# A change to a kernel

A Trainium2 kernel in raw Bass. Each change is traced through the code before it is run; then its result is given, and at the end why.

## The inputs

From the reference program:

~~~python
D_MODEL = 1024
BATCH = 1
SEQ = 256
DEPTH = 1
CTX_LEN = 256
GRID_W = 64
HEAD_DIM = 64
GQA_HEADS = 8
GQA_KV_HEADS = 2
GQA_GROUP = GQA_HEADS // GQA_KV_HEADS
DIFF_HEADS = 4
DIFF_V_DIM = 2 * HEAD_DIM
MIX_WIDTH = GQA_HEADS * HEAD_DIM + DIFF_HEADS * DIFF_V_DIM
A_Q_COLS = GQA_HEADS * HEAD_DIM
A_KV_COLS = GQA_KV_HEADS * HEAD_DIM
B_QK_COLS = DIFF_HEADS * 2 * HEAD_DIM
B_V_COLS = DIFF_HEADS * DIFF_V_DIM
QKV_COLS = A_Q_COLS + 2 * A_KV_COLS + 2 * B_QK_COLS + B_V_COLS
Q_BLOCK = 128
ROPE_THETA = 10000.0
N_EXPERTS = 32
TOP_K = 4
D_FF = D_MODEL
SWIGLU_ALPHA = 1.702
SWIGLU_LIMIT = 7.0
EXPERT_BLOCK = 128
N_MOD = 6
EPS = 1e-6
DEPTH_2 = 2
N_MIXERS = 2
N_RET = (DEPTH_2 + 1) // 2
N_S5 = DEPTH_2 // 2
RET_HEADS = 4
RET_DK = D_MODEL // RET_HEADS
RET_DV = 2 * RET_DK
RET_QK = RET_HEADS * RET_DK
RET_V = RET_HEADS * RET_DV
RET_PROJ = 2 * RET_QK + 2 * RET_V
RET_CHUNK = 128
ROPE_BASE = 10000.0
S5_GROUP = 16
S5_GROUPS = D_MODEL // S5_GROUP
S5_STATE = 64
def setup_inputs(seed=0):
    out = dict(first_inputs(seed))
    for name, value in second_inputs(seed + 1).items():
        if name != "x":
            out[name + "_2"] = value
    return out
def setup_inputs(seed=0):
    import zlib
    import numpy as np
    out = dict(_drawn_inputs(seed))
    spreads = {}
    factors = {'g_attn': 3.538,
     'gqa_q_norm': 8.0,
     'gqa_k_norm': 8.0,
     'b_router': 3.978,
     'b_in': 8.0,
     'b_out': 8.0,
     's5_lam_re_2': 64.0,
     's5_log_dt_2': 16.211,
     's5_b_re_2': 25.743,
     's5_b_im_2': 24.979,
     's5_c_re_2': 23.706,
     's5_c_im_2': 28.024,
     'ffn_conv_b_2': 5.172,
     'final_norm_g_2': 7.944,
     'diff_subln': 3.825,
     's5_lam_im_2': 5.839}
    for name, (base, spread) in spreads.items():
        noise = np.random.default_rng([zlib.crc32(name.encode()), seed]).standard_normal(out[name].shape)
        drawn = base * np.exp(spread * noise) if base else spread * noise
        out[name] = __import__('jax').numpy.asarray(drawn.astype(out[name].dtype))
    for name, factor in factors.items():
        out[name] = (out[name] * factor).astype(out[name].dtype)
    return out
~~~

## The kernel

This version passes the check below. Parts that the changes do not touch are left out, as marked.

~~~python
from contextlib import ExitStack
import numpy as np
import concourse.bass as bass
from concourse import mybir
F32 = mybir.dt.float32
I32 = mybir.dt.int32
U32 = mybir.dt.uint32
ALU = mybir.AluOpType
ACT = mybir.ActivationFunctionType
AX_X = mybir.AxisListType.X
P = 128
T = 256
TT = T // P
D = 1024
KD = D // P
HD = 64
EPS = 1e-6
N_KEYS = 512
# ... lines 19 to 23 left out
E = 32
# ... lines 25 to 27 left out
PAIRS = E // 2
MAX_JOBS = T * TOP_K // CAP
UP_TILES = 2
# ... lines 31 to 42 left out
LAG = 4
# ... lines 44 to 53 left out
RING = 6
SLAB = 4096
BANK = 512
ARENA = 17040
# ... lines 58 to 72 left out
for _name, _width in (
    ("ident", P), ("ones", P), ("eps", 1), ("pick", 8), ("head_ones", P), ("rope_perm", P), ("rope_cos", T),
    ("rope_sin", T), ("before", P), ("slots", (BLOCKS + 1) * CAP), ("experts", E),
# ... lines 76 to 82 left out
def constants():
    c = np.zeros((P, N_CONST), np.float32)
    def put(name, a):
        at, width = CONST[name]
# ... lines 87 to 106 left out
    put("experts", np.broadcast_to(np.arange(E), (P, E)))
# ... lines 108 to 112 left out
    put("eps", np.full((P, 1), EPS))
# ... lines 114 to 125 left out
MOD_NUMBER = {key: n for n, key in enumerate(MOD_KEYS)}
# ... lines 127 to 151 left out
def plan():
# ... lines 153 to 156 left out
        turn.update(among=banks, next=0)
# ... lines 158 to 170 left out
    for key in MOD_KEYS[:4]:
# ... lines 172 to 183 left out
    for t in range(STEPS):
        for group in ended:
            chunk(("cols", group))
        for key in ATT_SLABS[t]:
            slab(key, 0)
        ended = groups_ending(ATT_SLABS[t])
        if t % 2:
            chunk(("oa", t // 2) if t < 8 else ("ob", (t - 8) // 2))
# ... lines 192 to 195 left out
    chunk(("norm", 2), ("router", 0), ("htok", 0), ("htok", 1), ("htok", 2), ("htok", 3), ("pos", 0),
# ... lines 197 to 229 left out
    chunk(*(("s5y", part) for part in range(S5_PARTS)))
    for s in range(4):
        slab(("glu", s), 2)
    ffn(1)
    chunk(("norm", 8))
# ... lines 235 to 249 stand in the diff
            for n in range(4):
                held.append((queue.pop(0)[0], SLABS[("s5in", 1)] + (2 if n < 2 else 4)))
        if key == ("glu", 2):
            queue = held + queue
        at, freed[key] = queue.pop(0)
        loads[at] += 1
        slot[key], full[key] = at, 16 * loads[at]
        queue.append((at, key))
    return slot, full, freed, [at for at, _ in held]
SLOT, FULL, FREED, HELD = places()
class Steps:
    def __init__(self, eng, sem, base=0):
        self.eng, self.sem, self.base, self.n = eng, sem, base, 0
# ... lines 263 to 268 left out
def transformer_blocks_kernel(nc, small, const, xT, cT, pos, w_ada, w_qkv, w_o, w_router, w_in,
# ... lines 270 to 272 left out
    with ctx:
        def sb(name, shape, dt=F32):
            return ctx.enter_context(nc.sbuf_tensor(name, shape, dt))
        def sem(name):
            return ctx.enter_context(nc.semaphore(name))
        ring = sb("ring", [P, RING, SLAB])
# ... lines 279 to 281 left out
        sq = sb("sq", [P, KD, T])
# ... lines 283 to 290 left out
        arena = sb("arena", [P, ARENA])
        psum = ctx.enter_context(nc.psum_tensor("psum", [P, 8, BANK], F32))
# ... lines 293 to 298 left out
        def flat(ap):
            return ap.rearrange("p a b -> p (a b)")
        class Carve:
            def __init__(self, at=0):
                self.at = at
            def __call__(self, *shape):
                n = int(np.prod(shape))
                a = arena[:, self.at:self.at + n]
# ... lines 307 to 313 left out
        cut = Carve()
# ... lines 315 to 318 left out
        rope_t = cut(2, BANK)
# ... lines 320 to 329 left out
        cut = Carve()
        h_moe = cut(KD, T)
        h_tok = cut(TT, D)
        y_moe = cut(KD, T)
        x_e = cut(KD, P)
        h_cat = cut(4, BANK)
# ... lines 336 to 338 left out
        y_slot = cut(D)
        g_slot = cut(T)
        sel = cut(TT, P)
        gsel = cut(TT, P)
# ... lines 343 to 347 left out
        w_rt = arena[:, ARENA - KD * E:].rearrange("p (a b) -> p a b", b=E)
        b_out_sb = cut(D)
        logits = cut(TT, E)
        top = cut(TT, 8)
        top_i = cut(TT, 8)
        top_f = cut(TT, 8)
        top_e = cut(TT, 8)
        onehot = [rstd[:, n, :].rearrange("p (t r e) -> p t r e", t=TT, r=TOP_K) for n in range(2)]
        mask = cut(TT, E)
        gate = cut(TT, E)
        slot_of = cut(TT, E)
        gates_t = cut(T)
# ... lines 360 to 365 stand in the diff
        rq = cut(8, T)
        rk = cut(8, T)
        rv = cut(TT, 2048)
        rg = cut(16, T)
        cos2 = cut(T)
        sin2 = cut(T)
        rot = cut(2, 2 * T)
        rs = flat(sq[:, 4:6, :])
# ... lines 374 to 376 left out
        cut = Carve(after_h2)
# ... lines 378 to 381 left out
        cut = Carve(after_val)
# ... lines 383 to 386 left out
        state_1 = flat(b_turned.rearrange("p c u i -> p c (u i)")).rearrange("p (c u t) -> p c u t", c=2, t=S5_CHUNKS)
        b_powers = [a.rearrange("p (c u n) -> p c u n", c=2, n=P) for a in (flat(s5_k), ring[:, HELD[2], :])]
        inputs5 = flat(cos_t)
        b_in5 = inputs5[:, 0:1024].rearrange("p (a b c) -> p a b c", a=2, b=8)
        c_in5 = inputs5[:, 1024:2048].rearrange("p (a b c) -> p a b c", a=2, b=S5_PAIRS)
        c_f = [flat(sin_t)[:, 1024 * n:1024 * n + 1024].rearrange("p (a b c) -> p a b c", a=2, b=S5_PAIRS)
               for n in range(2)]
        cut = Carve(after_h2)
# ... lines 395 to 399 left out
        u_lag = flat(u5).rearrange("p (u t) -> p u t", t=S5_CHUNKS)
        y_lag = flat(gl).rearrange("p (u t) -> p u t", t=S5_CHUNKS)
        held = [ring[:, at, :] for at in HELD]
        assert HELD[1] == HELD[0] + 1 and HELD[3] == HELD[2] + 1
        s5_g = flat(ring[:, HELD[0]:HELD[0] + 2, :]).rearrange("p (u c n) -> p u c n", u=S5_PAIRS, c=2)
        s5_c_pow = flat(ring[:, HELD[2]:HELD[2] + 2, :]).rearrange("p (u c n) -> p u c n", u=S5_PAIRS, c=2)
        at = CONST["rope_perm"][0]
# ... lines 407 to 410 left out
        tab_t, tab_u = spare[:, 0:BANK], spare[:, BANK:2 * BANK]
# ... lines 412 to 414 left out
        decay_t = flat(sq[:]).rearrange("p (u t) -> p u t", t=S5_CHUNKS)
# ... lines 416 to 435 left out
        ring_full = [sem(f"ring_full{i}") for i in range(RING)]
# ... lines 437 to 465 left out
        lam_sum = sem("lam_sum")
        top_ready = sem("top_ready")
        top_exp = sem("top_exp")
        mask_ready = sem("mask_ready")
        slots_ready = sem("slots_ready")
# ... lines 471 to 476 stand in the diff
        sin_ready = sem("sin_ready")
        ret_tanh = sem("ret_tanh")
        ret_gate = sem("ret_gate")
        ret_qk = sem("ret_qk")
        ret_s = sem("ret_s")
# ... lines 482 to 522 left out
        class ExpertSems:
            def __init__(self):
                self.product_ready = sem("product_ready")
                self.rows_done = sem("rows_done")
# ... lines 527 to 539 left out
        moe = ExpertSems()
        x_moe = sem("x_after_experts")
        again_full = [sem(f"ring_full_again{j}") for j in range(6)]
        def cols(w, n0, n1):
            return w[:, n0:n1].rearrange("(k p) n -> p k n", p=P)
        def source(key):
            kind, s = (key, 0) if isinstance(key, str) else (key[0], key[-1])
            if kind == "ada":
                return cols(w_ada, BANK * s, BANK * s + BANK)
            if kind == "ada2":
                return cols(w_ada2[key[1]], BANK * s, BANK * s + BANK)
            if kind in QKV_COLS:
                return cols(w_qkv, *QKV_COLS[kind])
            if kind in ("wo0", "wo1"):
                n = int(kind[2])
                return cols(w_o, BANK * n, BANK * n + BANK)
            if kind in ("rq", "rk", "rv", "rg"):
                n = {"rq": 0, "rk": 2, "rv": 4, "rg": 8}[kind] + s
                return cols(w_ret, BANK * n, BANK * n + BANK)
            if kind == "rout":
                return w_rout[s]
            if kind == "up":
                return cols(w_up[key[1]], BANK * s, BANK * s + BANK)
            if kind == "down":
                return w_down[key[1], s]
            if kind == "s5in":
                return cols(w_s5in, BANK * s, BANK * s + BANK)
            assert kind == "glu"
            return cols(w_glu, BANK * s, BANK * s + BANK)
        QKV_COLS = {"qa": (0, 512), "kva": (512, 768), "qb": (768, 1280), "kb": (1280, 1792),
                    "vb": (1792, 2304)}
        def in_ring(slot, src):
            a, b = src.shape[1], src.shape[2]
            return ring[:, slot, 0:a * b].rearrange("p (a b) -> p a b", b=b)
        def in_rows(slot, k_tiles):
            return ring[:, slot, :].rearrange("p (a b) -> p a b", a=k_tiles)
        def slab(key):
            return in_ring(SLOT[key], source(key))
# ... lines 578 to 585 left out
        def read_ready(eng, key):
            eng.wait_ge(acc_ready, CHUNK[key] + 1)
# ... lines 588 to 592 left out
        def slab_left(eng, key):
            if key in MOD_NUMBER:
                eng.wait_ge(rows_used, MOD_NUMBER[key] + 1)
            elif key in EARLY_KEYS:
                eng.wait_ge(rout_ready, key[1] + 1)
            else:
                eng.wait_ge(acc_ready, SLABS[key])
# ... lines 600 to 610 left out
        QK_RSTD = [flat(rstd[:, 0:2, :]), flat(rstd[:, 2:4, :]), flat(sq[:, 6:8, :])]
        X_READY = {2: 1, 3: 2, 5: 3, 6: 4, 7: 5, 8: 6}
        NORMS = {
            0: (ctx_x, h_all[:, :, 0:T], 0, mod[:, 0:8, 1]),
            1: (x, h_all[:, :, T:N_KEYS], 1, mod[:, 0:8, 0]),
            2: (x, h_moe, 2, mod[:, 24:32, 0]),
# ... lines 617 to 637 left out
            return (rows if group < 6 else rows2)[:, group % 2, :]
        block = ctx.enter_context(nc.Block())
        @block.sync
        def _(sp):
            at_decay = CONST["decay"][0]
            sp.dma_start(smalls[:, 0:SMALL_FIRST], small[:, 0:SMALL_FIRST]).then_inc(small_in, 16)
            sp.dma_start(x[:], xT.rearrange("(k p) t -> p k t", p=P)).then_inc(x_in, 16)
# ... lines 645 to 651 stand in the diff
                return w[:, k_tiles * s:k_tiles * s + k_tiles, :]
            for n, key in enumerate(SLAB_KEYS[:SLABS_1]):
                if n >= RING:
                    slab_left(sp, SLAB_KEYS[n - RING])
                load(n, source(key))
                if n == 3:
                    sp.dma_start(smalls[:, SMALL_FIRST:], small[:, SMALL_FIRST:]).then_inc(small_rest_in, 16)
                if n == 5:
                    sp.dma_start(consts[:, CONST_FIRST:at_decay], const[:, CONST_FIRST:at_decay]
# ... lines 661 to 672 stand in the diff
                        sp.wait_ge(moe.product_ready, i * 6 - 2)
                    elif j < 4:
                        sp.wait_ge(moe.rows_done, i * 4)
                    elif j < 6:
# ... lines 677 to 683 stand in the diff
                if j < 2:
                    sp.wait_ge(moe.product_ready, 6 * PAIRS - 2)
                elif j < 4:
                    sp.wait_ge(moe.rows_done, 4 * PAIRS)
                else:
                    sp.wait_ge(moe.product_ready, 6 * PAIRS)
            def job_left(n, j):
                if j in (3, 5):
                    sp.wait_ge(moe.product_ready, n * 6 + (6 * PAIRS - 6 + j + 1))
                else:
                    sp.wait_ge(moe.rows_done, n * 4 + (4 * PAIRS - 4 + (j + 1 if j < 3 else 4)))
            with sp.If(n_jobs > 0):
                with sp.Fori(0, n_jobs) as i:
                    job = sp.value_load(jobs[0:1, bass.ds(i, 1)], min_val=0, max_val=(BLOCKS - 1) * E)
                    for j in range(6):
# ... lines 699 to 705 stand in the diff
                    job_left(n_jobs, n)
                elif isinstance(FREED[key], int):
                    sp.wait_ge(acc_ready, FREED[key])
                else:
                    slab_left(sp, FREED[key])
                load(SLOT[key], source(key))
            for n in range(4):
                sp.wait_ge(act_g, 2 * n + 2)
                sp.dma_start(outT.rearrange("(k p) t -> p k t", p=P)[:, 2 * n:2 * n + 2, :],
                             x[:, 2 * n:2 * n + 2, :]).then_inc(stored, 16)
            sp.wait_ge(stored, 64)
        @block.tensor
        def _(pe):
            order = {"next": 0, "loop": False}
# ... lines 720 to 727 left out
            def arrived(key):
                pe.wait_ge(ring_full[SLOT[key]], FULL[key])
            def features(key, rhs, per_chunk, k_tiles=KD, m_tiles=4, first=None):
                arrived(key)
                w = slab(key)
                for m in range(m_tiles):
# ... lines 734 to 736 left out
                    width = BANK // per_chunk
                    for k in range(k_tiles):
# ... lines 739 to 742 left out
                        ins = nc.tensor.matmul(bank(c)[:, at:at + n], w[:, k, m * P:m * P + P], r,
                                               start=(k == 0), stop=(k == k_tiles - 1))
# ... lines 745 to 754 left out
            def norm(i):
                begin(("norm", i))
                for k in range(KD):
                    pe.wait_ge(squares_ready, squares(i, k))
                    ins = nc.tensor.matmul(half(("norm", i), 0), con("ones"), sq[:, k, :],
# ... lines 760 to 808 left out
            for i in range(3):
                pe.wait_ge(qk_square, 1 if i < 2 else 2)
                nc.tensor.matmul(psum[:, 4 + i, :], con("head_ones"), flat(sq[:, 2 * i:2 * i + 2, :]),
# ... lines 812 to 814 left out
            for t in range(KEY_TILES):
# ... lines 816 to 820 left out
                for i in ROPES_AFTER[t]:
# ... lines 822 to 828 left out
                    src = flat(q_all[:, 2 * i:2 * i + 2, :]) if i < 4 else k_all[:, i - 4, T:N_KEYS]
                    end(nc.tensor.matmul(bank(("rope", i))[:, 0:src.shape[-1]], con("rope_perm"), src,
# ... lines 831 to 865 left out
            def values_b(j):
                key = ("ob", j)
# ... lines 868 to 912 left out
            for i in range(2):
                pe.wait_ge(qk_square, 3 + i)
                nc.tensor.matmul(psum[:, 4 + i, :], con("ones"), flat(sq[:, 2 * i:2 * i + 2, :]),
# ... lines 916 to 926 left out
            for t in range(TT):
                for k in range(KD):
                    if t == 0:
                        pe.wait_ge(h_ready, H_BASE[2] + k + 1)
                    ins = nc.tensor.matmul(bank(("router", 0))[:, t * E:t * E + E],
                                           h_moe[:, k, t * P:t * P + P], w_rt[:, k, :],
                                           start=(k == 0), stop=(k == KD - 1))
            end(ins)
            for c in range(4):
                begin(("htok", c))
                for m in range(4):
                    k = 4 * (c % 2) + m
                    ins = nc.tensor.transpose(bank(("htok", c))[:, m * P:m * P + P],
                                              h_moe[:, k, (c // 2) * P:(c // 2) * P + P], con("ident"))
# ... lines 941 to 944 left out
            nc.tensor.matmul(b[:, 0:E], con("before"), mask[:, 0, :], start=True, stop=True)
            nc.tensor.matmul(b[:, E:2 * E], con("ones"), mask[:, 0, :], start=True, stop=False)
            nc.tensor.matmul(b[:, E:2 * E], con("before"), mask[:, 1, :], start=False, stop=True)
# ... lines 948 to 951 left out
            for t in range(TT):
# ... lines 953 to 955 left out
            for c in range(4):
                copied(pe, ("htok", c))
            copied(pe, ("pos", 0))
            def gather(s, halves, n):
                width = CAP * halves
                pe.wait_ge(s.sel_ready, n)
                for c in range(2):
                    for m in range(4):
                        k = 4 * c + m
                        for t in range(TT):
                            ins = nc.tensor.matmul(psum[:, c, m * P:m * P + width],
                                                   h_tok[:, t, k * P:k * P + P], sel[:, t, 0:width],
                                                   start=(t == 0), stop=(t == TT - 1))
                    ins.then_inc(s.gather_ready, 1)
            def scatter(s, at, free_at):
                for c in range(4):
                    pe.wait_ge(s.x_free[c % 2], free_at + c // 2)
                    for m in range(2):
                        k = 2 * c + m
                        ins = nc.tensor.matmul(psum[:, 6 + c % 2, m * T:m * T + T],
# ... lines 976 to 982 stand in the diff
                        full(halves * j + e)
                    last = j - j0 == n_slabs - 1
                    order = [(kk, p) for kk in range(k_tiles) for p in banks]
                    if last or halves == 1:
                        order.sort(key=lambda t: t[1])
# ... lines 988 to 998 stand in the diff
                    if not last:
                        ins.then_inc(s.rows_done, 1)
                def up(j):
                    rows(j, x_e, UP_TILES, 4, (0, 1, 2, 3), 0)
                def down(j):
                    rows(j, lin, DOWN_TILES, 2, (4, 5), 4)
                def turn_h(c):
                    pe.wait_ge(s.h_copied, i * 4 + (c + 1))
                    pe.wait_ge(s.x_free[c % 2], i * 4 + (c // 2 + 1))
                    for m in range(4):
                        out, of = psum[:, 6 + c % 2, m * P:m * P + width], h_cat[:, c, m * P:m * P + P]
                        if halves == 2:
# ... lines 1011 to 1019 left out
                gather(s, halves, i + 2)
                pe.wait_ge(s.y_copied, i * 2 + 2)
                scatter(s, 4, i * 4 + 3)
                for t in range(TT):
# ... lines 1024 to 1031 left out
                scatter(s, 0, n * 4 + 1)
            gather(moe, 2, 1)
            pe.wait_ge(bout_in, 16)
            copied(pe, ("gates", 0))
            for k in range(KD):
                ins = nc.tensor.matmul(psum[:, 4 + k // 2, T * (k % 2):T * (k % 2) + T],
# ... lines 1038 to 1054 stand in the diff
                pe.wait_ge(squares_ready, squares(3, k))
                nc.tensor.matmul(half(("norm", 3), 0), con("ones"), sq[:, k, :], start=(k == 0), stop=(k == KD - 1))
                ins = nc.tensor.matmul(psum[:, 4, 0:T], g_square[:, k:k + 1].to_broadcast([P, P]), sq[:, k, :],
                                       start=(k == 0), stop=(k == KD - 1))
            end(ins)
            for s in range(2):
# ... lines 1061 to 1063 left out
            for s in range(4):
                arrived(("rv", s))
                tokens(("rv", s), lambda k, t: h2[:, k, t * P:t * P + P], TT, BANK)
# ... lines 1067 to 1076 left out
            for step in RET_STEPS:
# ... lines 1078 to 1089 left out
                if kind == "rs":
                    for m in range(TT):
# ... lines 1092 to 1094 left out
                elif kind == "ro":
                    c = step[2]
                    if c == 0:
                        pe.wait_ge(ret_s, h + 1)
                        if h == 0:
                            for s in range(4):
                                for t in range(TT):
                                    copied(pe, (("rv", s), t))
                    for m in range(2):
                        for t in range(TT):
# ... lines 1105 to 1113 left out
                else:
                    pe.wait_ge(ret_sq, h + 1)
                    for k in range(4):
                        ins = nc.tensor.matmul(half(step, 0), con("ones"), sq[:, k, :],
# ... lines 1118 to 1123 left out
            for s in range(EARLY_ROUT, 4):
                features(("rout", s), lambda k: rg[:, k, :], 2, k_tiles=16, m_tiles=2)
# ... lines 1126 to 1134 left out
            def turn_g(part):
                pe.wait_ge(s5_b_powers, part // 2 + 1)
                pe.wait_ge(s5_g_copied, part)
                for u in range(PART):
                    for c in range(2):
                        at = (2 * u + c) * P
                        ins = nc.tensor.transpose(flat(psum[:, 4:8, :])[:, at:at + P],
# ... lines 1142 to 1153 left out
            def ffn(layer):
# ... lines 1155 to 1162 left out
                for s in range(8):
                    if layer == 0 and s == 6:
                        sum_k()
                    features(("down", layer, s), lambda k: val[:, k, :], 1, k_tiles=KF, m_tiles=1,
# ... lines 1167 to 1169 left out
            def chunk_inputs(part):
# ... lines 1171 to 1176 left out
                for u in range(PART):
                    for c in range(2):
                        at = (PART * c + u) * S5_CHUNKS
                        ins = nc.tensor.matmul(flat(psum[:, b:b + 2, :])[:, at:at + S5_CHUNKS],
# ... lines 1181 to 1248 left out
        def _(act):
            own = Steps(act, act_step)
            def norm(i):
                src = NORMS[i][0]
                if i == 1:
                    act.wait_ge(x_in, 16)
                elif i == 0:
                    act.wait_ge(ctx_in, 16)
                    read_ready(act, ("norm", 1))
                if i < 2:
                    nc.scalar.activation(sq[:], src[:], ACT.Square).then_inc(squares_ready, 1)
                    return
                for n in range(4):
# ... lines 1262 to 1267 left out
                    nc.scalar.activation(sq[:, 2 * n:2 * n + 2, :], src[:, 2 * n:2 * n + 2, :], ACT.Square
# ... lines 1269 to 1271 left out
            def guesses(pairs, n, signal):
                for out, src in pairs:
                    own.mark(nc.scalar.activation(out, src, ACT.Ln, scale=1.0 / n, bias=con("eps")))
# ... lines 1275 to 1277 left out
            def guess(key, out, width, n, signal):
                read_ready(act, key)
                guesses([(out, bank(key)[:, 0:width])], n, signal)
            def apply(i):
                guess(("norm", i), rstd[:, 0, :], T, D, guess_ready)
# ... lines 1283 to 1320 left out
            def copy(key, out, width=BANK, scale=1.0):
                read_ready(act, key)
                src = bank(key)[:, 0:width]
                if len(out.shape) == 3:
                    src = src.rearrange("p (a b) -> p a b", b=out.shape[2])
# ... lines 1326 to 1331 left out
            nc.scalar.activation(sq[:, 0:4, :], q_all[:, 0:4, :], ACT.Square).then_inc(qk_square, 1)
            nc.scalar.activation(flat(sq[:, 4:6, :]), k_all[:, 0, :], ACT.Square).then_inc(qk_square, 1)
# ... lines 1334 to 1349 left out
            def copy_turned(t, a):
# ... lines 1351 to 1358 left out
                src = psum[:, 6 + n % 2, :].rearrange("p (k t) -> p k t", t=P)
                nc.scalar.activation(turned_at(t, a)[:, :, b * P:b * P + P], src, ACT.Copy).then_inc(pt_ready, 1)
# ... lines 1361 to 1393 left out
            def copy_bank(s, out, src, signal):
                nc.scalar.activation(out, src, ACT.Copy).then_inc(signal, 1)
# ... lines 1396 to 1401 left out
            def experts(s, halves, i):
                width = CAP * halves
                for c in range(4):
                    act.wait_ge(s.product_ready, i * 6 + (c + 1))
                    copy_bank(s, h_cat[:, c, :], psum[:, c, :], s.h_copied)
                act.wait_ge(s.glu_ready, i + 1)
                nc.scalar.activation(tanh_e[:, :, 0:width], glu[:, :, 0:width], ACT.Tanh, scale=ALPHA / 2
                                     ).then_inc(s.tanh_ready, 1)
                gathered(s, halves, i * 2 + 2)
                act.wait_ge(s.gates_turned, i + 1)
                copy_bank(s, g_slot, psum[:, 2, 0:T], s.gates_copied)
                for c in range(2):
                    act.wait_ge(s.product_ready, i * 6 + (4 + c + 1))
                    copy_bank(s, y_slot[:, BANK * c:BANK * c + BANK], psum[:, 4 + c, :], s.y_copied)
# ... lines 1416 to 1423 left out
            act.wait_ge(moe.x_copied, n_jobs * 2 + (2 * PAIRS + 2))
# ... lines 1425 to 1458 left out
            for step in RET_STEPS:
# ... lines 1460 to 1468 left out
                elif kind == "rmean":
# ... lines 1470 to 1472 left out
                    nc.scalar.activation(sq[:, 0:4, :], ro[:], ACT.Square).then_inc(ret_sq, 1)
# ... lines 1474 to 1482 left out
            def copy_k():
                act.wait_ge(s5_zeroed, 1)
                act.wait_ge(s5_k_summed, 1)
                for q in range(4):
                    src = flat(psum[32 * q:32 * q + 32, 4:6, :]).rearrange("p (j n) -> p j n", n=P)
# ... lines 1488 to 1538 left out
            for part in range(S5_PARTS):
                key = (("s5in", part // 2), part % 2)
                read_ready(act, key)
                src = two(bank(key)).rearrange("p m (t a) -> p m t a", a=LAG)
# ... lines 1543 to 1585 left out
        def _(dve):
            own = Steps(dve, dve_step)
            V = nc.vector
            def refine(src, y, v, t, n, guess_sem, count):
# ... lines 1590 to 1595 left out
            def norm(i):
                src, out, row, _ = NORMS[i]
# ... lines 1598 to 1613 left out
            def modulation(group):
# ... lines 1615 to 1617 left out
                if group < 3:
                    src = bank(key)[:, 0:32].rearrange("p (m s c) -> p s m c", s=4, c=2)
# ... lines 1620 to 1622 left out
                else:
                    layer = group // 3 - 1
                    src = bank(key)[:, 0:32].rearrange("p (m n) -> p n m", n=8)[:, 0:4, :]
# ... lines 1626 to 1648 left out
            for i, y in enumerate(QK_RSTD):
                dve.wait_ge(qknorm_ready, i + 1)
                own.link(refine(psum[:, 4 + i, :], y, rope_t[:, 0, :], rope_t[:, 1, :], HD, qk_guess, i + 1))
                src = flat(q_all[:, 2 * i:2 * i + 2, :]) if i < 2 else k_all[:, 0, :]
                V.scalar_tensor_tensor(out=src, in0=src, scalar=sml("g_q" if i < 2 else "g_k"), in1=y,
                                       op0=ALU.mult, op1=ALU.mult).then_inc(q_normed, 1)
            dve.wait_ge(q_normed, 3)
            for n_done, i in enumerate(i for after in ROPES_AFTER for i in after):
                key = ("rope", i)
                read_ready(dve, key)
# ... lines 1659 to 1724 left out
            def add_to_x(key, m0, gate_col, n=2, last=None):
                read_ready(dve, key)
# ... lines 1727 to 1738 left out
            for n, key in enumerate(keys):
# ... lines 1740 to 1744 left out
            read_ready(dve, key)
            read_done(V.tensor_tensor(logits, bank(key)[:, 0:TT * E].rearrange("p (a b) -> p a b", b=E),
                                      over_tiles(sml("b_router"), TT), ALU.add), key)
            copied(dve, key)
            for t in range(TT):
# ... lines 1750 to 1752 left out
            V.tensor_tensor(top_e[:, :, 0:TOP_K], top[:, :, 0:TOP_K],
                            top[:, :, 0:1].to_broadcast([P, TT, TOP_K]), ALU.subtract).then_inc(top_ready, 1)
            shape = [P, TT, TOP_K, E]
# ... lines 1756 to 1759 left out
            own.link(V.tensor_tensor(onehot[0], con("experts").unsqueeze(1).unsqueeze(1).to_broadcast(shape),
# ... lines 1761 to 1765 left out
            own.link(V.tensor_tensor(top_e[:, :, 0:TOP_K], top_e[:, :, 0:TOP_K],
                                     gate_sum[:, 2:4].unsqueeze(2).to_broadcast([P, TT, TOP_K]), ALU.mult))
# ... lines 1768 to 1770 left out
            read_ready(dve, key)
# ... lines 1772 to 1784 left out
            def select(s, halves, experts_of, b):
                for h in range(halves):
                    for t in range(TT):
# ... lines 1788 to 1795 left out
            def experts(s, halves, i, experts_of, b, next_experts, next_b):
                width = CAP * halves
                step = Steps(dve, s.step, i * 9)
                dve.wait_ge(s.rows_done, i * 4 + 1)
                for h in range(2):
                    e = one(experts_of[h % halves])
                    for t in range(TT):
                        step.mark(V.tensor_scalar(gsel[:, t, CAP * h:CAP * h + CAP], block_slots(b),
                                                  slot_of[:, t, e], gate[:, t, e], ALU.is_equal, ALU.mult))
                for h in range(2):
                    ins = V.tensor_copy(bias[:, h, :], sml("b_in").rearrange("p (e k) -> p e k", k=16)
                                        [:, one(experts_of[h % halves]), :].rearrange("p a k -> p (a k)"))
                    step.mark(ins)
                dve.wait_ge(s.step, step.base + step.n)
                select(s, halves, next_experts, next_b)
                for c in range(4):
                    dve.wait_ge(s.x_ready, i * 8 + (c + 1))
                    dst = (glu if c < 2 else lin)[:, 4 * (c % 2):4 * (c % 2) + 4, 0:width]
                    src = psum[:, 6 + c % 2, :].rearrange("p (a b) -> p a b", b=P)[:, :, 0:width]
                    bb = bias[:, 0:halves, 4 * c:4 * c + 4].rearrange("p e k -> p k e")
                    V.tensor_tensor(dst.rearrange("p k (e n) -> p k e n", n=CAP),
                                    src.rearrange("p k (e n) -> p k e n", n=CAP),
                                    bb.unsqueeze(3).to_broadcast([P, 4, halves, CAP]), ALU.add
                                    ).then_inc(s.x_free[c % 2], 1)
                    if c % 2 == 0:
                        continue
                    for bank_free in s.x_free:
                        dve.wait_ge(bank_free, i * 4 + (c // 2 + 2))
                    if c == 1:
                        V.tensor_scalar(glu[:, :, 0:width], glu[:, :, 0:width], LIMIT, None, ALU.min
                                        ).then_inc(s.glu_ready, 1)
                t_e, g_e, l_e = tanh_e[:, :, 0:width], glu[:, :, 0:width], lin[:, :, 0:width]
                step.link(V.tensor_scalar(l_e, l_e, LIMIT, -LIMIT, ALU.min, ALU.max))
                step.link(V.tensor_scalar(l_e, l_e, 0.5, 0.5, ALU.mult, ALU.add))
                dve.wait_ge(s.tanh_ready, i + 1)
                step.link(V.scalar_tensor_tensor(out=t_e, in0=t_e, scalar=1.0, in1=g_e, op0=ALU.add, op1=ALU.mult))
                V.tensor_tensor(l_e, l_e, t_e, ALU.mult).then_inc(s.act_ready, 1)
                add_scattered(s, i * 8 + 4)
                assert step.n == 9
# ... lines 1835 to 1854 left out
            select(moe, 2, (0, 1), 0)
            own.link(V.memset(y_slot, 0.0))
            own.link(V.memset(g_slot, 0.0))
            for c in range(2):
                dve.sem_inc(moe.y_copied, 1)
            for c in range(4):
                dve.wait_ge(bout_ready, c + 1)
                V.tensor_copy(y_moe[:, 2 * c:2 * c + 2, :], two(psum[:, 4 + c, :])).then_inc(bout_read, 1)
# ... lines 1863 to 1868 stand in the diff
            n_flags = (BLOCKS - 1) * E
            own.link(V.tensor_tensor_scan(out=cum, data0=con("ones")[:, 0:n_flags], data1=flat(flags), initial=0.0,
                                          op0=ALU.mult, op1=ALU.add))
            n_list = MAX_JOBS + 2
            cmp = flat(h_moe)[:, 0:n_list * n_flags].rearrange("p (a b) -> p a b", b=n_flags)
            own.link(V.tensor_tensor(cmp, over_tiles(cum, n_list),
                                     con("slots")[:, 0:n_list].unsqueeze(2).to_broadcast([P, n_list, n_flags]),
                                     ALU.is_le))
# ... lines 1877 to 1883 stand in the diff
                at = jobs[0:1, 0:1] if isinstance(i, int) else jobs[0:1, bass.ds(i, 1)]
                job = dve.value_load(at, min_val=0, max_val=(BLOCKS - 1) * E)
                return (job % E, job % E), job // E + 1
            experts(moe, 2, PAIRS - 1, (E - 2, E - 1), 0, *job_at(0))
            n_jobs = dve.value_load(jobs[0:1, MAX_JOBS + 2:MAX_JOBS + 3], min_val=0, max_val=MAX_JOBS)
            with dve.If(n_jobs > 0):
                with dve.Fori(0, n_jobs) as i:
                    experts(moe, 1, i + PAIRS, *job_at(i), *job_at(i + 1))
            last_scattered(moe, n_jobs + PAIRS)
            V.memset(tiny[:, 499:500], 0.0).then_inc(x_ready, 1)
            key = ("norm", 3)
            y, v, t = flat(rstd[:, 0:2, :]), rstd[:, 2:4, :], flat(sq[:, 0:2, :])
            read_ready(dve, key)
            own.mark(V.tensor_scalar(v[:, 0, :], half(key, 0), 1.0 / D, EPS, ALU.mult, ALU.add))
            read_done(V.tensor_scalar(v[:, 1, :], psum[:, 4, 0:T], 1.0 / D, None, ALU.mult), key)
# ... lines 1899 to 1904 left out
            own.link(V.scalar_tensor_tensor(out=t, in0=t, scalar=-0.5, in1=flat(v), op0=ALU.mult, op1=ALU.mult))
# ... lines 1906 to 1928 left out
            for n, (name, dst) in enumerate((("rq", rq), ("rk", rk))):
                for h in range(RET_HEADS):
                    key = ((name, h // 2), h % 2)
                    read_ready(dve, key)
# ... lines 1933 to 1993 left out
            for step in RET_STEPS:
# ... lines 1995 to 1999 left out
                elif kind == "rs":
                    read_ready(dve, key)
                    if h:
                        read_ready(dve, ("ro", h - 1, 1))
# ... lines 2004 to 2007 left out
                elif kind == "rmean":
                    read_ready(dve, key)
# ... lines 2010 to 2014 left out
                elif kind == "rvar":
                    read_ready(dve, key)
# ... lines 2017 to 2021 left out
                    V.scalar_tensor_tensor(out=flat(g), in0=flat(ro), scalar=0.5, in1=flat(g), op0=ALU.mult,
# ... lines 2023 to 2040 left out
            for s, key in enumerate(keys):
# ... lines 2042 to 2045 left out
            def ffn(layer):
# ... lines 2047 to 2073 left out
                for s, key in enumerate(keys):
                    add_to_x(key, s, mod2[:, layer, 40:48], n=1)
                x_complete(keys)
            def finish(layer, m):
# ... lines 2078 to 2082 left out
                v = flat(val[:, 2 * m:2 * m + 2, :])
# ... lines 2084 to 2109 left out
            def from_frame(part):
                out = states[part % 2]
                if part >= 2:
                    read_ready(dve, ("s5y", part - 2))
# ... lines 2114 to 2343 left out
~~~

## The check

Each version is built for the chip and then run in the instruction-level simulator with its race detector on. The run must end, and the outputs must be finite and agree with the reference within bounds. A version can fail by a data race, a semaphore race, a deadlock, NaN or inf, wrong values, a read of memory that it has not written, or a refusal by the build. The simulator fills memory that was never written with NaN and refuses most reads of bytes that still belong to an earlier tile.

## Change 1, to the kernel above

~~~diff
--- before.py
+++ after.py
@@ -235,15 +235,19 @@
     return chunks, bank, use, slabs, rope_uses, before_loop
 CHUNK, BANK_OF, USE, SLABS, ROPE_USES, SLABS_1 = plan()
 SLAB_KEYS = list(SLABS)
-MOE_SLABS = 12 * PAIRS
+EARLY_SLABS = 2
+MOE_SLABS = 12 * PAIRS - EARLY_SLABS
+MOE_0 = SLABS_1 - EARLY_SLABS
+def slot_at(n):
+    return (n + 2) % RING
 def places():
     slot, full, freed = {}, {}, {}
     loads = [0] * RING
     for n in range(SLABS_1 + MOE_SLABS):
-        loads[n % RING] += 1
+        loads[slot_at(n)] += 1
         if n < SLABS_1:
-            slot[SLAB_KEYS[n]], full[SLAB_KEYS[n]] = n % RING, 16 * loads[n % RING]
-    queue = [((SLABS_1 + n) % RING, None) for n in range(RING)]
+            slot[SLAB_KEYS[n]], full[SLAB_KEYS[n]] = slot_at(n), 16 * loads[slot_at(n)]
+    queue = [(slot_at(MOE_0 + n), None) for n in range(RING)]
     held = []
     for key in SLAB_KEYS[SLABS_1:]:
         if key == ("up", 0, 2):
@@ -360,6 +364,8 @@
         assert cut.at <= ARENA - KD * E
         count = tiny[:, 400:432]
         gate_sum = tiny[:, 434:438]
+        at = KD * T + TT * D + KD * T + KD * P
+        early_w = [arena[:, at:at + SLAB].rearrange("p (a b) -> p a b", a=UP_TILES), (flat(h_moe), flat(sq))]
         cut = Carve()
         h2 = cut(KD, T)
         after_h2 = cut.at
@@ -471,6 +477,7 @@
         y_init = sem("y_init")
         over_ready = sem("over_ready")
         bout_ready = sem("bout_ready")
+        early_in = [sem(f"early_in{n}") for n in range(2)]
         bout_read = sem("bout_read")
         pos_ready = sem("pos_ready")
         angle_ready = sem("angle_ready")
@@ -645,7 +652,7 @@
             sp.dma_start(consts[:, 0:CONST_FIRST], const[:, 0:CONST_FIRST]).then_inc(const_in, 16)
             sp.dma_start(ctx_x, cT.rearrange("(k p) t -> p k t", p=P)).then_inc(ctx_in, 16)
             def load(n, src):
-                sp.dma_start(in_ring(n % RING, src), src).then_inc(ring_full[n % RING], 16)
+                sp.dma_start(in_ring(slot_at(n), src), src).then_inc(ring_full[slot_at(n)], 16)
             def expert_source(e, s):
                 w, s, k_tiles = (w_in, s, UP_TILES) if s < 4 else (w_out, s - 4, DOWN_TILES)
                 w = w[bass.ds(e, 1)].rearrange("a (k p) n -> p (a k) n", p=P)
@@ -661,12 +668,20 @@
                                  ).then_inc(const_rest_in, 16)
                 if n == 8:
                     sp.dma_start(consts[:, at_decay:], const[:, at_decay:]).then_inc(decay_in, 16)
-            for j in range(12):
-                if j < RING:
-                    slab_left(sp, SLAB_KEYS[SLABS_1 + j - RING])
+            for q in range(12 - EARLY_SLABS):
+                j = q if q < 2 else q + EARLY_SLABS
+                if q == 4:
+                    read_ready(sp, ("ob", 3))
+                    sp.dma_start(early_w[0], expert_source(0, 1)).then_inc(early_in[0], 16)
+                if q == RING:
+                    read_ready(sp, ("htok", 3))
+                    for kk, out in enumerate(early_w[1]):
+                        sp.dma_start(out, expert_source(1, 1)[:, kk, :]).then_inc(early_in[1], 16)
+                if q < RING:
+                    slab_left(sp, SLAB_KEYS[SLABS_1 + q - RING])
                 else:
-                    sp.wait_ge(moe.rows_done, (j - RING) // 2 + 1)
-                load(SLABS_1 + j, expert_source(j % 2, j // 2))
+                    sp.wait_ge(moe.rows_done, 1 if q < 8 else 3)
+                load(SLABS_1 + q, expert_source(j % 2, j // 2))
             with sp.Fori(1, PAIRS) as i:
                 for j in range(12):
                     if j < 2:
@@ -677,7 +692,7 @@
                         sp.wait_ge(moe.product_ready, i * 6)
                     else:
                         sp.wait_ge(moe.rows_done, i * 4 + (j // 2 - 2))
-                    load(SLABS_1 + j, expert_source(i * 2 + j % 2, j // 2))
+                    load(MOE_0 + j, expert_source(i * 2 + j % 2, j // 2))
             sp.wait_ge(over_ready, 1)
             n_jobs = sp.value_load(jobs[0:1, MAX_JOBS + 2:MAX_JOBS + 3], min_val=0, max_val=MAX_JOBS)
             def last_pair_left(j):
@@ -699,7 +714,7 @@
                         last_pair_left(j)
                         job_left(i, j)
                         src = expert_source(job % E, j)
-                        sp.dma_start(in_ring((SLABS_1 + j) % RING, src), src).then_inc(again_full[j], 16)
+                        sp.dma_start(in_ring(slot_at(MOE_0 + j), src), src).then_inc(again_full[j], 16)
             for n, key in enumerate(SLAB_KEYS[SLABS_1:]):
                 if n < RING:
                     last_pair_left(n)
@@ -976,7 +991,7 @@
                                                y_slot[:, k * P:k * P + P], g_slot,
                                                start=True, stop=True)
                     ins.then_inc(s.x_ready, 1)
-            def experts(s, halves, i, full, ring_slot):
+            def experts(s, halves, i, full, tile):
                 width = CAP * halves
                 def rows(j, act, k_tiles, n_slabs, banks, j0):
                     for e in range(halves):
@@ -988,11 +1003,11 @@
                     for kk, p in order:
                         k = k_tiles * (j - j0) + kk
                         for e in range(halves):
-                            w = in_rows(ring_slot(halves * j + e), k_tiles)
+                            w = tile(halves * j + e, k_tiles, kk)
                             at = CAP * (e if halves == 2 else k % 2)
                             n0 = BANK * (p - banks[0])
                             ins = nc.tensor.matmul(psum[at:at + CAP, p, :], act[:, k, CAP * e:CAP * e + CAP],
-                                                   w[:, kk, n0:n0 + BANK], start=(k < 3 - halves),
+                                                   w[:, n0:n0 + BANK], start=(k < 3 - halves),
                                                    stop=(k >= KD - 3 + halves))
                         if last and kk == k_tiles - 1:
                             ins.then_inc(s.product_ready, 1)
@@ -1038,17 +1053,31 @@
                                        b_out_sb[0:E, k * P:k * P + P], gates_t[0:E, :], start=True, stop=True)
                 if k % 2:
                     ins.then_inc(bout_ready, 1)
-            with pe.Fori(0, PAIRS) as i:
+            def tile_in_ring(j, k_tiles, kk):
+                return in_rows(slot_at(MOE_0 + j), k_tiles)[:, kk, :]
+            def first_full(j):
+                if j in (2, 3):
+                    pe.wait_ge(early_in[j - 2], 16 * (j - 1))
+                else:
+                    n = SLABS_1 + j if j < 2 else MOE_0 + j
+                    pe.wait_ge(ring_full[slot_at(n)], 16 * (n // RING + 1))
+            def first_tile(j, k_tiles, kk):
+                if j == 2:
+                    return early_w[0][:, kk, :]
+                if j == 3:
+                    return early_w[1][kk]
+                return in_rows(slot_at(SLABS_1 + j if j < 2 else MOE_0 + j), k_tiles)[:, kk, :]
+            experts(moe, 2, 0, first_full, first_tile)
+            with pe.Fori(1, PAIRS) as i:
                 def full(j):
-                    n = SLABS_1 + j
-                    pe.wait_ge(ring_full[n % RING], i * 32 + 16 * (n // RING + 1))
-                experts(moe, 2, i, full, lambda j: (SLABS_1 + j) % RING)
+                    n = MOE_0 + j
+                    pe.wait_ge(ring_full[slot_at(n)], i * 32 + 16 * (n // RING + 1))
+                experts(moe, 2, i, full, tile_in_ring)
             pe.wait_ge(over_ready, 1)
             n_jobs = pe.value_load(jobs[0:1, MAX_JOBS + 2:MAX_JOBS + 3], min_val=0, max_val=MAX_JOBS)
             with pe.If(n_jobs > 0):
                 with pe.Fori(0, n_jobs) as i:
-                    experts(moe, 1, i + PAIRS, lambda j: pe.wait_ge(again_full[j], i * 16 + 16),
-                            lambda j: (SLABS_1 + j) % RING)
+                    experts(moe, 1, i + PAIRS, lambda j: pe.wait_ge(again_full[j], i * 16 + 16), tile_in_ring)
             last_scatter(moe, n_jobs + PAIRS)
             begin(("norm", 3))
             for k in range(KD):
@@ -1863,6 +1892,7 @@
             dve.wait_ge(bout_read, 4)
             for c in range(2):
                 dve.sem_inc(moe.x_free[c], 1)
+            experts(moe, 2, 0, (0, 1), 0, (2, 3), 0)
             for b in range(1, BLOCKS):
                 own.mark(V.tensor_scalar(flags[:, b - 1, :], count, float(CAP * b), None, ALU.is_gt))
             dve.wait_ge(dve_step, own.n)
@@ -1877,7 +1907,7 @@
             own.mark(V.tensor_reduce(jobs_f[:, 0:n_list], cmp, AX_X, ALU.add))
             own.link(V.tensor_copy(jobs_f[:, n_list:n_list + 1], cum[:, n_flags - 1:n_flags]))
             V.tensor_copy(jobs, jobs_f).then_inc(over_ready, 1)
-            with dve.Fori(0, PAIRS - 1) as i:
+            with dve.Fori(1, PAIRS - 1) as i:
                 experts(moe, 2, i, (i * 2, i * 2 + 1), 0, (i * 2 + 2, i * 2 + 3), 0)
             dve.wait_ge(over_ready, 1)
             def job_at(i):
~~~

### Trace

1. Hunks in order.
- plan/places: `EARLY_SLABS`, `MOE_SLABS` 190, `MOE_0 = SLABS_1 - 2`, `slot_at(n) = (n + 2) % RING`.
- `early_w`: arena columns from `KD*T + TT*D + KD*T + KD*P`, plus `h_moe` and `sq`.
- New semaphores `early_in[0..1]`.
- SP: slot mapping, first-pair loads, loop loads, job loads.
- PE: `experts` takes `tile`; pair 0 is peeled; loop starts at 1.
- DVE: pair 0 is peeled ahead of the flags/`cmp` code; loop is 1 to 14.

2. Ring numbering. Loads run n = 0 to SLABS_1-1, then q = 0..9 as n = SLABS_1+q, then pair i, slab j as n = MOE_0+12i+j. For i=1, j=0 this is SLABS_1+10, directly after q=9. For i=15, j=11 it is SLABS_1+189, the last of SLABS_1+190. There is no gap and no repeat. The count on a slot after load n is n//6+1 because the shift permutes whole residue classes. In the loop, `i * 32 + 16 * (n // RING + 1)` with n = MOE_0+j gives the same number, since 12i adds 2i loads per slot.

3. Do the later slabs still find their slots? `queue` starts at `slot_at(MOE_0 + n)` = (SLABS_1+n)%6, the old start, so `SLOT` after the experts and `HELD` are as before, and the HELD adjacency asserts still see the same values. `FULL` now counts 190 expert loads, which is what SP issues. Job loads use `slot_at(MOE_0 + j)`, read by `tile_in_ring` with the same expression. Agreement holds.

4. First-pair indices. q=0,1 give j=0,1 in n=SLABS_1+j. q=2..9 give j=4..11 in n=SLABS_1+j-2=MOE_0+j. `first_full` and `first_tile` use exactly this split. j=2 is `expert_source(0, 1)`, j=3 is `expert_source(1, 1)`, as `j % 2, j // 2` would give. `early_in[0]` receives 16 and is awaited at 16; `early_in[1]` receives two DMAs and is awaited at 32. The Trainium skill's DMA page warns that an intermediate count of a shared semaphore proves nothing; here the wait is for the full total of both, so both halves have landed.

5. Shapes. An up slab is two k tiles of 2048 columns (4096 = SLAB). `early_w[0]` is [128, 2, 2048]; `flat(h_moe)` and `flat(sq)` are [128, 2048] each, matching `expert_source(1, 1)[:, kk, :]`. `tile` now yields [128, width], sliced `w[:, n0:n0 + BANK]`; for down, `in_rows(slot, 4)[:, kk, :]` is 1024 wide and n0 is at most 512. Operands stay SBUF for TensorE.

6. Is a ring slot overwritten while PE reads it? `rows_done` rises once per non-last slab: 3 in up, 1 in down.
- q=6,7 replace q=0,1 (up slab 0): wait 1, right.
- q=8,9 replace q=2,3, which are j=4,5 (up slab 2): wait 3, right; the old waits would have been 2.
- Pair 1, j=0,1 replace q=4,5, j=6,7 (last up slab): `product_ready` 4.
- j=2,3 replace j=8,9: `rows_done` 4.
- j=4,5 replace j=10,11: `product_ready` 6.
- j=6,7 replace pair 1's j=0,1: `rows_done` 5.
A middle pair, i=7, repeats this with 40, 28, 42, 29. Closed.
The pre-loop boundary also holds: q<6 awaits `SLAB_KEYS[SLABS_1 + q - RING]`, six loads back, hence the same slot.

7. `early_w[0]` offset: 2048+2048+2048+1024 = 7168, ending 11264. In the expert carve that starts exactly at `h_cat` (7168 to 9216) and takes 2048 columns of what lines 336-338 cut. Does anything write `h_cat` before slab j=2 is read? ACT writes it only after `act.wait_ge(s.product_ready, i * 6 + (c + 1))`, raised on last-slab matmuls. TensorE matmuls complete in program order by the Trainium skill's TensorE page, so slab 1 has been read. `glu`, `lin` and `tanh_e`, three of the names used and not cut in the printed lines, are written after `x_ready` or later. Which three names lines 336-338 hold is left out; three 1024-column products fit there, and `y_slot`, memset early, would then start at 12288, beyond 11264.

8. What held 7168..11264 in the attention phase? SP first does `read_ready(sp, ("ob", 3))`. Lines 315-318 are left out. From widths, h_all is 4096 columns, q_all 2048, k_all 5×512 = 2560 and values 4×640 = 2560, a sum of exactly 11264, with `rope_t` cut next. If the carve is in that order, the early slab covers only part of k_all and the values. The last chunk reading values is ("ob", 3), the last STEPS chunk, and PE finishes in order. The order of those lines is an inference, so this place keeps some risk.

9. `early_w[1]`: `h_moe` is written by DVE's norm 2, then in place by ACT, and read by PE for router and `htok`. The wait is `read_ready(sp, ("htok", 3))`, the last transposes of `h_moe`; PE's `h_ready` waits cover all eight writes before it. `sq` was written by ACT for norm 2 and read by PE's ("norm", 2), earlier on PE. Any DVE scratch of norm 2 precedes `normed_ready` in DVE's queue, which ACT awaits before the writes that raise `h_ready`. The next printed `sq` writers are norm 3's squares; PE reads those after all experts and ACT's printed wait on `moe.x_copied` precedes that part. Left-out lines could touch `sq` in between; none printed does.

10. Does `cmp = flat(h_moe)...` destroy slab j=3? In the old place it would. The new `experts(moe, 2, 0, (0, 1), 0, (2, 3), 0)` stands ahead of it, and inside it DVE waits `s.x_ready` at 1 and upward, incremented by PE after `up`. So the write follows all reads of `h_moe`, and pairs from 1 on use `tile_in_ring`. Closed by that wait.

11. DVE counters. Steps base for i=0 is 0, ends at 9; the loop at i=1 starts at base 9, through 14, then the last call at 15. Next experts of pair 0 are (2, 3), what i=0 gave before. The `x_free` increments still precede pair 0. Steps `own` is separate and merely continues afterwards. Plain integer arguments are already used by the `PAIRS - 1` call.

12. Deadlock? SP blocks at q=4 on ("ob", 3) after all SLABS_1 loads were issued, and at q=6 on ("htok", 3), which needs norm 2 and the router, none needing an expert slab in the printed lines. PE's pair 0 needs q=0..9 and the early loads; q=6..9 need only `rows_done` 1 and 3, reached with j=0..5. q=2,3 (j=4,5) are issued before q=6, so 3 is reachable. `over_ready` is raised later, but SP, PE and DVE await it only after their loops over pairs; PE's pair 1 can wait for DVE without DVE waiting for PE during `cmp`. No cycle appears.

13. Weighing. Slots, counts, waits, shapes and the moved DVE block agree. The riskiest access is the DMA into arena 7168..11264 while attention winds down, closed by `read_ready(sp, ("ob", 3))` as far as the inferred carve goes; next is `cmp` over `h_moe`, closed by the `x_ready` waits of the peeled pair. The forecast is a pass, with the residue resting on left-out carve lines.

Verdict before the run: it passes the check (chance of passing: 82 in 100).

### Result

The version failed with a data race.

~~~text
RaceCondition: Single-core race (core 0)
WRITE(ring) without proper synchronization with prior op WRITE(ring) that updates ring_full_again2 to 16, but this WRITE only waited on ring_full_again2 >= 0. Both are SDMA packets (numbered per (queue, engine) ring, over the whole run, in the order their producers registered them): prior is packets on HWDGE queue of SP (qSPDynamicHW) engines 0,1,2,3,4,5,6,7,8,9,10,11,12,13,14,15 (#233 on engine 0); current is packets on HWDGE queue of SP (qSPDynamicHW) engines 0,1,2,3,4,5,6,7,8,9,10,11,12,13,14,15 (#237 on engine 0): same ring (engine 0), but no packet from #233 up to (not including) #237 car [cut]
Prior Instruction I-297 :  SP DMACopy out=[dt.float32@ring_set+12288:[[24576, 128], [2048, 2], [1, 2048]], R64[SP_bcreg0_lo:SP_bcreg0_hi]] in=[dt.float32@in_w_in_dram_set:R[SP_tmp_295][[2048, 128], [262144, 2], [1, 2048]], R64[SP_bcreg0_lo:SP_bcreg0_hi]] queue=qSPDynamicHW mode=Copy oob_is_err=True cce_op=AluOpType.bypass single_packet=False ant_dge_precooked=True  update:S[ring_full_again2]+=16
Current Instruction I-337 :  SP DMACopy wait:S[rows_done]>=R[SP_tmp_334] out=[dt.float32@ring_set+12288:[[24576, 128], [512, 8], [1, 512]]] in=[dt.float32@in_w_ret_dram_set:[[6144, 128], [786432, 8], [1, 512]]] queue=qSPDynamicHW mode=Copy oob_is_err=True cce_op=AluOpType.bypass single_packet=False ant_dge_precooked=True  update:S[ring_full3]+=16
~~~

## Trying a fix

The message (its middle is cut) has SP load `w_ret` at column 0, which is `("rq", 0)`, into ring offset 12288 = 3 * `SLAB`, slot 3, where job slab 2 was loaded under `ring_full_again2`. By `slot_at(MOE_0 + j)` that puts slab 0 in slot 1, and `places()` gives slot 1 to the first key after the experts. The call `load(SLOT[key], source(key))` passes a slot, but the change made `load` apply `slot_at`, so 1 becomes 3. Formerly `n % RING` left a slot unchanged. The wait for slab 0 on `rows_done` comes before PE waits for slab 2, hence count 0. Data and `ring_full` increment must both go to `SLOT[key]`, which `arrived` and `slab` use. The other `load` calls pass load numbers and need the shift, so only this call is mended.

~~~diff
--- before.py
+++ after.py
@@ -724,5 +724,5 @@
                 else:
                     slab_left(sp, FREED[key])
-                load(SLOT[key], source(key))
+                sp.dma_start(slab(key), source(key)).then_inc(ring_full[SLOT[key]], 16)
             for n in range(4):
                 sp.wait_ge(act_g, 2 * n + 2)
~~~

The call now writes the view that `slab(key)` gives PE and raises the semaphore that `arrived` awaits, so slot, `FULL` count and the waits of `last_pair_left`, `job_left` and `FREED` agree again. No count or space changes. The run had already reached the loads after the jobs without a report on the early slabs. A fault hidden behind this one, in the later layers or in the values, remains possible but unlikely. Chance of passing: 90 in 100.

The patched version passed the check.

The run confirms the slot cause and the one-line patch. It cures the fault: data and `ring_full` increment again share `SLOT[key]`, with no added wait, and nothing of the change is given up. The other printed `load` calls pass load numbers, so no other place needs mending. That `("rq", 0)` is the first key after the experts rests on left-out lines of `plan()`. The patched version was not run on a chip.

## Why change 1 failed

A helper that maps load numbers to slots may be given a slot only while its mapping leaves slots unchanged. The old `n % RING` did so for 0 to 5, which protected the unchanged call; `(n + 2) % RING` does not.

A chip would be harmed (not run): by the code, I-337 can overwrite expert weights not yet consumed, and later layers wait on and read a slot that this load did not fill.

The trace in hindsight. Step 3 went wrong. It asked whether "the later slabs still find their slots", checked `places()`, the `HELD` asserts and the job loads, and closed with "Agreement holds". The call that performs those later loads was never evaluated, though it is printed just below the job loop and the new body of `load` is in the diff.

Step 2 tested `slot_at` on load numbers alone, so the second kind of argument went unseen. Its sums, and those of steps 6 to 8, recount correctly. Step 12's finding of no cycle covered the expert phase but not the later layers, whose slot semaphores were wrong. Step 13's "Slots, counts, waits, shapes and the moved DVE block agree" is false for the slots of the later loads and for the waits tied to them. The forecast of a pass rested on it, and the two accesses that step 13 ranks as riskiest are unchanged in the patched version, which passed.

To carry over. When a helper's mapping changes, evaluate every call of the helper, including unchanged ones, and check whether each passes a running number or an already mapped slot.
